# A change to a kernel

A Trainium2 kernel in Tile. Each change is traced through the code before it is run; then its result is given, and at the end why.

## The inputs

From the reference program:

~~~python
D_MODEL = 1024
BATCH = 1
SEQ = 2048
DEPTH = 1
DEC_BATCH = 8
DEC_SEQ = 1
PAST_LEN = 16384
PAGE_SIZE = 128
D_A = D_MODEL
H_A = 4
DH_A = D_A // H_A
CONV_W = 4
D_B = D_MODEL
G_B = 4
DG_B = D_B // G_B
CHUNK = 128
D_PLE = 256
EPS = 1e-6
IN_SPLITS = (2 * D_A, D_A, D_A, D_A, H_A, H_A, D_B, D_B, D_B, D_MODEL, D_MODEL)
N_IN = 5 * D_A + 2 * H_A + 3 * D_B + 2 * D_MODEL
kernel_name = 'hybrid_mlstm_chunkmlp_decode_step'
_drawn_inputs = setup_inputs
def setup_inputs(seed: int = 0) -> dict:
    key = jax.random.key(seed)
    ks = jax.random.split(key, 32)
    def nrm(k, shape, s):
        return jax.random.normal(k, shape, jnp.float32) * s
    b_gates = jnp.concatenate([
        nrm(ks[10], (DEPTH, H_A), 0.1),
        jnp.linspace(3.0, 6.0, H_A, dtype=jnp.float32)[None, :] + nrm(ks[11], (DEPTH, H_A), 0.1)], axis=-1)
    return {
        'x_prompt': nrm(ks[0], (BATCH, SEQ, D_MODEL), 1.0),
        'x_sample': nrm(ks[1], (DEC_BATCH, DEC_SEQ, D_MODEL), 1.0),
        'state_C': nrm(ks[2], (DEPTH, DEC_BATCH, H_A, DH_A, DH_A), DH_A ** -0.5),
        'state_n': nrm(ks[3], (DEPTH, DEC_BATCH, H_A, DH_A), DH_A ** -0.5),
        'state_m': nrm(ks[4], (DEPTH, DEC_BATCH, H_A), 1.0),
        'state_conv': nrm(ks[5], (DEPTH, DEC_BATCH, CONV_W - 1, 2 * D_A), 1.0),
        'p_prompt': nrm(ks[6], (DEPTH, BATCH, SEQ, D_PLE), 1.0),
        'p_sample': nrm(ks[7], (DEPTH, DEC_BATCH, DEC_SEQ, D_PLE), 1.0),
        'g_pre': 1.0 + nrm(ks[8], (DEPTH, D_MODEL), 0.01),
        'w_in': nrm(ks[9], (DEPTH, D_MODEL, N_IN), D_MODEL ** -0.5),
        'b_gates': b_gates,
        'conv_w': nrm(ks[12], (DEPTH, CONV_W, 2 * D_A), CONV_W ** -0.5),
        'conv_b': nrm(ks[13], (DEPTH, 2 * D_A), 0.01),
        'g_head': 1.0 + nrm(ks[14], (DEPTH, D_A), 0.01),
        'g_lnv': 1.0 + nrm(ks[15], (DEPTH, D_B), 0.01),
        'b_lnv': nrm(ks[16], (DEPTH, D_B), 0.01),
        'w_s': nrm(ks[17], (DEPTH, G_B, CHUNK, CHUNK), CHUNK ** -0.5),
        'b_s': 1.0 + nrm(ks[18], (DEPTH, G_B, CHUNK), 0.1),
        'w_pa': nrm(ks[19], (DEPTH, D_A, D_MODEL), D_A ** -0.5),
        'w_pb': nrm(ks[20], (DEPTH, D_B, D_MODEL), D_B ** -0.5),
        'w_out': nrm(ks[21], (DEPTH, D_MODEL, D_MODEL), D_MODEL ** -0.5),
        'g_post': 1.0 + nrm(ks[22], (DEPTH, D_MODEL), 0.01),
        'w_ple': nrm(ks[23], (DEPTH, D_PLE, D_MODEL), D_PLE ** -0.5),
        'w_ple_gate': nrm(ks[24], (DEPTH, D_MODEL, D_MODEL), D_MODEL ** -0.5),
        'g_ple': 1.0 + nrm(ks[25], (DEPTH, D_MODEL), 0.01),
    }
def setup_inputs(seed=0):
    import zlib
    import numpy as np
    out = dict(_drawn_inputs(seed))
    spreads = {}
    factors = {'g_pre': 3.068,
     'g_head': 157.601,
     'g_lnv': 121.122,
     'b_lnv': 114.766,
     'g_post': 132.468,
     'g_ple': 200.0,
     'conv_b': 8.0,
     'b_s': 4.024}
    for name, (base, spread) in spreads.items():
        noise = np.random.default_rng([zlib.crc32(name.encode()), seed]).standard_normal(out[name].shape)
        drawn = base * np.exp(spread * noise) if base else spread * noise
        out[name] = __import__('jax').numpy.asarray(drawn.astype(out[name].dtype))
    for name, factor in factors.items():
        out[name] = (out[name] * factor).astype(out[name].dtype)
    return out
~~~

## The kernel

This version passes the check below. Parts that the changes do not touch are left out, as marked.

~~~python
from contextlib import ExitStack
import concourse.bass as bass
import concourse.tile as tile
from concourse import mybir
from concourse._compat import with_exitstack
from concourse.masks import make_identity
F32 = mybir.dt.float32
F32R = mybir.dt.float32r
AF = mybir.ActivationFunctionType
ALU = mybir.AluOpType
AX = mybir.AxisListType
PSUM = bass.MemoryType.PSUM
P = 128
D = 1024
K = D // P
H = 4
DH = 256
DV = DH + 2
NB = 8
SEQ = 2048
CH = 128
TP = 512
NC = TP // CH
NP = SEQ // TP
NS = 8
TPS = TP + NS
EPS = 1e-6
NEG = -1.0e30
C_Q, C_K, C_V, C_O, C_ZA = 0, 1024, 2048, 3072, 4096
C_IG, C_FG = 5120, 5124
C_U, C_VB, C_ZB, C_GA, C_GB = 5128, 6152, 7176, 8200, 9224
class Src:
    def __init__(self, hi, lo):
        self.hi, self.lo = hi, lo
    def get(self, k, low, a, b):
        return (self.lo if low else self.hi)[k // 2][:, k % 2, a:b]
@with_exitstack
def tile_layer(ctx: ExitStack, tc: tile.TileContext, I, O):
    nc = tc.nc
    V, S, G, T = nc.vector, nc.scalar, nc.gpsimd, nc.tensor
    cp = ctx.enter_context(tc.tile_pool(name="const", bufs=1))
    hp = ctx.enter_context(tc.tile_pool(name="hT", bufs=8))
    pp = ctx.enter_context(tc.tile_pool(name="p4", bufs=24))
    wp = ctx.enter_context(tc.tile_pool(name="w", bufs=3))
    tp = ctx.enter_context(tc.tile_pool(name="t2", bufs=9))
    sp = ctx.enter_context(tc.tile_pool(name="small", bufs=2))
    pa = ctx.enter_context(tc.tile_pool(name="acc", bufs=8, space=PSUM))
    dp = ctx.enter_context(tc.tile_pool(name="scratch", bufs=1, space=bass.MemoryType.DRAM))
    def const(shape, name, dt=F32):
        return cp.tile(shape, dt, tag=name, name=name)
    def piece(shape, dt=F32, name="pc"):
        return pp.tile(shape, dt, tag="p4", name=name)
    def tmp(shape=(P, 524), name="tmp"):
        return tp.tile(list(shape), F32, tag="t2", name=name)
    def acc(shape=(P, 512), name="acc"):
        return pa.tile(list(shape), F32, tag="acc", name=name)
    def smp(shape=(P, 512), name="smp"):
        return pa.tile(list(shape), F32, tag="acc", name=name)
    def small(shape, name):
        return sp.tile(list(shape), F32, tag=name, name=name)
    def once(shape, name):
        return sp.tile(list(shape), F32, tag=name, name=name, bufs=1)
    def load(out, in_):
        nc.sync.dma_start(out=out, in_=in_)
    def store(out, in_):
        nc.sync.dma_start(out=out, in_=in_)
    def copy(out, in_, scale=None):
        if scale is None:
            S.activation(out, in_, AF.Copy)
        else:
            S.activation(out, in_, AF.Copy, scale=scale)
    def sub_hi(eng, lo, full, hi):
        eng.tensor_tensor(lo, full, hi.bitcast(F32), op=ALU.subtract)
    qa, qb, qc = [], [], []
    def advance(q):
        while q:
            try:
                next(q[0])
                return
            except StopIteration:
                q.pop(0)
    def pump():
        advance(qa)
        advance(qb)
        advance(qc)
    def drain(q):
        while q:
            advance(q)
# ... lines 89 to 99 left out
    bg = const([P, 8], "bg")
    wgraw = const([P, K, 8], "wgraw")
    wmT = const([P, H, P], "wmT")
    biasT = const([P, K, P], "biasT")
# ... lines 104 to 108 left out
    svd = dp.tile([NS, D], F32, tag="svd", name="svd")
    mds = [dp.tile([H, TP], F32, tag=f"md{i}", name=f"md{i}") for i in range(2)]
    def consts_vecs():
        vrow = tmp([104, P], "vrow")
        load(vrow[0:8, :], I["g_pre"].rearrange("o (k p) -> (o k) p", p=P))
        load(vrow[8:16, :], I["g_head"].rearrange("o (k p) -> (o k) p", p=P))
        load(vrow[16:24, :], I["g_lnv"].rearrange("o (k p) -> (o k) p", p=P))
        load(vrow[24:40, :], I["conv_b"].rearrange("o (k p) -> (o k) p", p=P))
        load(vrow[40:104, :], I["conv_w"].rearrange("o j (k p) -> (o j k) p", p=P))
        vps = smp()
        T.transpose(vps[:, 0:104], vrow[0:104, :], ident[0:104, 0:104])
        V.tensor_copy(vecs, vps[:, 0:104])
    def consts_a():
        load(bg, I["b_gates"][0].partition_broadcast(P))
        G.memset(ones, 1.0)
        G.memset(zrow, 0.0)
        G.memset(rows, 0.0)
        G.memset(mask, 0.0)
        G.affine_select(out=mask, in_=mask, compare_op=ALU.is_ge, fill=NEG, base=0,
                        pattern=[[1, P]], channel_multiplier=-1)
        G.memset(cext, 0.0)
        G.memset(halo, 0.0)
        G.memset(mcar, 0.0)
    def consts_b():
        wsr = tmp([P, H, P], "wsr")
        load(wsr, I["w_s"][0].rearrange("g t s -> t g s"))
        for g in range(H):
            G.affine_select(out=wsr[:, g, :], in_=wsr[:, g, :], compare_op=ALU.is_ge, fill=0.0, base=0,
                            pattern=[[-1, P]], channel_multiplier=1)
        blv = piece([P, D])
        load(blv, I["b_lnv"][0].partition_broadcast(P))
        bsr = tmp([1, H, P], "bsr")
        load(bsr, I["b_s"][0:1])
        yield
        yield
# ... lines 144 to 152 left out
                T.matmul(bps[:, j, :], blv[:, d * P:(d + 1) * P], wmT[:, d // 2, :], start=True, stop=False)
                T.matmul(bps[:, j, :], ones[0:1, :], bsr[0:1, d // 2, :], start=False, stop=True)
            V.tensor_copy(biasT[:, 4 * jj:4 * jj + 4, :], bps)
            yield
    def pow_rstd(out, ms):
        G.tensor_scalar(out, ms, EPS, None, op0=ALU.add)
        G.tensor_tensor(out, out, mhalf[0:out.shape[0], 0:out.shape[1]], op=ALU.pow)
    def sumsq(x, acc_out, n, scale):
        rws = x.shape[0]
        junk = tmp(name="junk")
        S.activation(junk[0:rws, 0:n], x, AF.Square, scale=scale, accum_out=acc_out)
    low = [G]
    def split_w(raw, shape, eng=None):
        hi = wp.tile([P] + shape, F32R, tag="whi", name="whi", bufs=2)
        lo = wp.tile([P] + shape, F32R, tag="wlo", name="wlo", bufs=2)
        copy(hi, raw)
        sub_hi(eng or low[0], lo, raw, hi)
        return hi, lo
    def wunit(w, k0, nk, c0, nw, extra=None, eng=None):
        ne = 0 if extra is None else 8
        raw = wp.tile([P, nk, nw + ne], F32, tag="wraw", name="wraw")
        load(raw[:, :, 0:nw], w[k0 * P:(k0 + nk) * P, c0:c0 + nw].rearrange("(k p) c -> p k c", p=P))
        if ne:
            G.tensor_copy(raw[:, :, nw:nw + ne], extra[:, k0:k0 + nk, :])
        return split_w(raw, [nk, nw + ne], eng)
    def segs(p):
        return [(0, 256), (256, TPS)] if p == 0 else [(0, TP)]
    def gemm_feat(w, c0, src, p):
        hi, lo = wunit(w, 0, K, c0, P)
        out = [(acc(), a, b) for a, b in segs(p)]
        for k in range(K):
            for wt, low in ((hi, 0), (hi, 1), (lo, 0)):
                for t, a, b in out:
                    T.matmul(t[:, 0:b - a], wt[:, k, :], src.get(k, low, a, b),
                             start=(k == 0 and wt is hi and not low), stop=(k == K - 1 and wt is lo))
        return [(t[:, 0:b - a], a, b) for t, a, b in out]
    def gemm_tok(w, c0, src, slhs, nk=K, extra=None, pre=None):
        n = 256 + (0 if extra is None else 8)
        if extra is None:
            out = [acc([P, 2, 256]) for _ in range(2)]
            tiles = [out[c // 2][:, c % 2, :] for c in range(NC)]
        else:
            out = None
            tiles = [acc([P, n]) for _ in range(NC)]
        so = smp([40, n]) if slhs is not None else None
        step = min(4, nk)
        if pre:
            for c in range(NC):
                for kk in range(nk):
                    hi, lo = pre[kk // step]
                    for xl, wt in ((0, hi), (0, lo), (1, hi)):
                        T.matmul(tiles[c], src.get(kk, xl, c * CH, (c + 1) * CH), wt[:, kk % step, :],
                                 start=(kk == 0 and not xl and wt is hi), stop=(kk == nk - 1 and xl == 1))
        for k0 in range(0, nk, step):
            hi, lo = pre[k0 // step] if pre else wunit(w, k0, step, c0, 256, extra)
            for c in range(NC) if not pre else ():
                for k in range(step):
                    kk = k0 + k
                    for xl, wt in ((0, hi), (0, lo), (1, hi)):
                        T.matmul(tiles[c], src.get(kk, xl, c * CH, (c + 1) * CH), wt[:, k, :],
                                 start=(kk == 0 and not xl and wt is hi and (c % 2 == 0 or out is None)),
                                 stop=(kk == nk - 1 and xl == 1 and (c % 2 == 1 or out is None)))
            if slhs is not None:
                for k in range(step):
                    kk = k0 + k
                    for wt in (hi, lo):
                        T.matmul(so, slhs[:, kk, :], wt[:, k, :],
                                 start=(kk == 0 and wt is hi), stop=(kk == nk - 1 and wt is lo))
            if k0 + step < nk:
                pump()
        return tiles, out, so
    def samp_sum(dst, so, c0=0, n=256):
        t = tmp(name="ssum")
        copy(t[0:NS, 0:n], so[32:40, c0:c0 + n])
        V.tensor_tensor(dst, so[0:NS, c0:c0 + n], t[0:NS, 0:n], op=ALU.add)
    def new_src(pool, tag):
        hi = [pool.tile([P, 2, TPS], F32R, tag=tag, name=f"{tag}h") for _ in range(4)]
        lo = [pool.tile([P, 2, TPS], F32R, tag=tag, name=f"{tag}l") for _ in range(4)]
        return Src(hi, lo)
    def samp_split(src, full, npc=4):
        for j in range(npc):
            hi, lo = src.hi[j][:, :, TP:TPS], src.lo[j][:, :, TP:TPS]
            copy(hi, full[:, 2 * j:2 * j + 2, :])
            sub_hi(V, lo, full[:, 2 * j:2 * j + 2, :], hi)
    def samp_lhs(src, npc=4, tag="slhs"):
        t = sp.tile([P, 2 * npc, 40], F32R, tag=tag, name=tag, bufs=1)
        V.memset(t.bitcast(F32), 0.0)
        for j in range(npc):
            V.tensor_copy(t[:, 2 * j:2 * j + 2, 0:8], src.hi[j][:, :, TP:TPS].bitcast(F32))
            V.tensor_copy(t[:, 2 * j:2 * j + 2, 32:40], src.lo[j][:, :, TP:TPS].bitcast(F32))
        return t
    def samp_T(dst, x, n):
        t = smp([P, n, NS])
        for k in range(n):
            T.transpose(t[:, k, :], x[0:NS, k * P:(k + 1) * P], ident[0:NS, 0:NS])
        V.tensor_copy(dst, t)
    def split_T(dst, t, kk, c):
        for i in range(2):
            j = 2 * kk + i
            hi = dst.hi[j][:, :, c * CH:(c + 1) * CH]
            copy(hi, t[:, 2 * i:2 * i + 2, :])
            sub_hi(V, dst.lo[j][:, :, c * CH:(c + 1) * CH], t[:, 2 * i:2 * i + 2, :], hi)
    def hprep(p, src):
        ss = small([P, NC + 1, 2], "hss")
        ms = small([P, NC + 1], "hms")
        rs = small([P, NC + 1], "hrs")
        gp = None
        for c in range(NC + (1 if p == 0 else 0)):
            n = P if c < NC else NS
            x = piece([P, D], name="x")
            load(x[0:n], I["x_prompt"][0, p * TP + c * CH:p * TP + (c + 1) * CH, :] if c < NC
                 else I["x_sample"][:, 0, :])
            if gp is None:
                gp = piece([P, D], name="gp")
                load(gp, I["g_pre"][0].partition_broadcast(P))
            for i in range(2):
                sumsq(x[0:n, i * 512:(i + 1) * 512], ss[0:n, c, i:i + 1], 512, 1.0 / 32.0)
            V.tensor_tensor(ms[0:n, c:c + 1], ss[0:n, c, 0:1], ss[0:n, c, 1:2], op=ALU.add)
            pow_rstd(rs[0:n, c:c + 1], ms[0:n, c:c + 1])
            V.scalar_tensor_tensor(x[0:n], x[0:n], rs[0:n, c:c + 1], gp[0:n], op0=ALU.mult, op1=ALU.mult)
            yield
            if c < NC:
                for kk in range(2):
                    t = smp([P, 4, P])
                    for k in range(4):
                        T.transpose(t[:, k, :], x[:, (4 * kk + k) * P:(4 * kk + k + 1) * P], ident)
                    split_T(src, t, kk, c)
            else:
                xt = once([P, K, NS], "xst")
                samp_T(xt, x, K)
                samp_split(src, xt)
            yield
    class Gates:
        pass
    def gates(p, tiles, so, gt):
        n = NC + (1 if p == 0 else 0)
        gs = small([P, NC + 1, 8], "gs")
# ... lines 290 to 299 left out
        V.tensor_scalar(z, e, 2.0, None, op0=ALU.add)
        V.reciprocal(z, z)
        V.tensor_tensor(z, z, e, op=ALU.mult)
        V.tensor_tensor(w, z, z, op=ALU.mult)
# ... lines 304 to 306 left out
        V.scalar_tensor_tensor(q, q, 1.0, z, op0=ALU.add, op1=ALU.mult)
        V.tensor_scalar(xf, xf, 0.0, None, op0=ALU.min)
# ... lines 309 to 318 left out
        for c in range(NC):
            sl = slice(c * CH, (c + 1) * CH)
            V.tensor_tensor_scan(fc[:, sl], ones[0:H, :], lfp[:, sl], 0.0, op0=ALU.mult, op1=ALU.add)
        V.tensor_tensor(rows[0:H, :], igp, fc, op=ALU.subtract)
        for c in range(NC):
            sl = slice(c * CH, (c + 1) * CH)
            last = (c + 1) * CH - 1
            V.tensor_tensor_scan(mm[:, sl], zrow, rows[0:H, sl], mc[:, c:c + 1], op0=ALU.add, op1=ALU.max)
            V.tensor_tensor(mc[:, c + 1:c + 2], fc[:, last:last + 1], mm[:, last:last + 1], op=ALU.add)
        V.tensor_copy(mcar, mc[:, NC:NC + 1])
        for c in range(NC):
            sl = slice(c * CH, (c + 1) * CH)
            V.tensor_scalar(rows[32:32 + H, sl], mm[:, sl], -1.0, mc[:, c:c + 1], op0=ALU.mult, op1=ALU.add)
        V.scalar_tensor_tensor(rows[64:64 + H, :], fc, -1.0, mm, op0=ALU.mult, op1=ALU.subtract)
        nm = tmp(name="gn")[0:H, 0:TP]
        V.tensor_scalar(nm, mm, -1.0, None, op0=ALU.mult)
        md = mds[p % 2]
        store(md, nm)
        dt = [piece([P, 2, TP], name="dt") for _ in range(2)]
        for i in range(2):
            load(dt[i], md[2 * i:2 * i + 2, :].partition_broadcast(P))
        gt.d = [dt[h // 2][:, h % 2, :] for h in range(H)]
        if p == 0:
            sm = once([NS, H], "smm")
            load(sm, I["state_m"][0])
            t, mn, ar = once([NS, H], "sgt"), once([NS, H], "smn"), once([NS, 3, H], "sar")
            V.tensor_tensor(t, gs[0:NS, NC, 4:8], sm, op=ALU.add)
# ... lines 346 to 364 left out
        at = small([P, NC, H], "at")
# ... lines 366 to 372 left out
        gt.fst = small([P, H, NC], "fst")
        S.activation(gt.fst, fps, AF.Exp)
        yield
        for h in range(H):
            d = gt.d[h]
            for c in range(NC):
                dc = d[:, c * CH:(c + 1) * CH]
                V.scalar_tensor_tensor(dc, dc, at[:, c, h:h + 1], mask, op0=ALU.add, op1=ALU.add)
            S.activation(d, d, AF.Exp)
            if h % 2:
                yield
    def conv(p, ct, src, dst, kscale):
        out = gemm_feat(I["w_in"][0], ct * P, src, p)
        raw, y, sg = tmp(name="raw"), tmp(name="y"), tmp(name="sg")
        G.tensor_copy(raw[:, 0:3], halo[:, ct, :])
        for t, a, b in out:
            copy(raw[:, 3 + a:3 + b], t)
        V.tensor_scalar(y[:, 0:TP], raw[:, 0:TP], convw[:, 0, ct:ct + 1], convb[:, ct:ct + 1],
                        op0=ALU.mult, op1=ALU.add)
        for j in range(1, 4):
            V.scalar_tensor_tensor(y[:, 0:TP], raw[:, j:j + TP], convw[:, j, ct:ct + 1], y[:, 0:TP],
                                   op0=ALU.mult, op1=ALU.add)
        G.tensor_copy(halo[:, ct, :], raw[:, TP:TP + 3])
        if p == 0:
            G.tensor_copy(sqk[:, ct, :], raw[:, 3 + TP:3 + TPS])
        S.activation(sg[:, 0:TP], y[:, 0:TP], AF.Sigmoid)
        if kscale is None:
            V.tensor_tensor(dst, y[:, 0:TP], sg[:, 0:TP], op=ALU.mult)
        else:
            V.scalar_tensor_tensor(dst, y[:, 0:TP], kscale, sg[:, 0:TP], op0=ALU.mult, op1=ALU.mult)
    def out_gate(p, ct, src, dst):
        so, sz = tmp(name="so"), tmp(name="sz")
        n = TPS if p == 0 else TP
        for t, a, b in gemm_feat(I["w_in"][0], C_O + ct * P, src, p):
            S.activation(so[:, a:b], t, AF.Sigmoid)
        pump()
        for t, a, b in gemm_feat(I["w_in"][0], C_ZA + ct * P, src, p):
            S.activation(sz[:, a:b], t, AF.Sigmoid)
            V.scalar_tensor_tensor(sz[:, a:b], t, ghead[:, ct:ct + 1], sz[:, a:b], op0=ALU.mult, op1=ALU.mult)
        G.tensor_tensor(dst, sz[:, 0:TP], so[:, 0:TP], op=ALU.mult)
        if p == 0:
            V.tensor_tensor(sgate[:, ct, :], sz[:, TP:TPS], so[:, TP:TPS], op=ALU.mult)
        pump()
    def split_to(hi, lo, full, eng):
        copy(hi, full)
        sub_hi(eng, lo, full, hi)
    def attention(h, q, k, g, v, gt, ya):
        vh, vl = v
        def split_c():
            hi = tp.tile([P, 2, DV], F32R, tag="t2", name="ch")
            lo = tp.tile([P, 2, DV], F32R, tag="t2", name="cl")
            split_to(hi, lo, cext[:, h], V)
            return hi, lo
        def mm3(out, terms):
            n = len(terms)
            for i, (a, b) in enumerate(terms):
                T.matmul(out, a, b, start=(i == 0), stop=(i == n - 1))
        sps = smp([P, NC, CH])
        for c in range(NC):
            for kt in range(2):
                sl = slice(c * CH, (c + 1) * CH)
                T.matmul(sps[:, c, :], k[:, kt, sl], q[:, kt, sl], start=(kt == 0), stop=(kt == 1))
        kh, kl = piece([P, NC, DH], F32R, "kwh"), piece([P, NC, DH], F32R, "kwl")
        for cc in range(NC // 2):
            kps = smp([P, 2, DH])
            for c in range(2):
                for kt in range(2):
                    c0 = (2 * cc + c) * CH
                    T.transpose(kps[:, c, kt * P:(kt + 1) * P], k[:, kt, c0:c0 + CH], ident)
            for c in range(2):
                cg = 2 * cc + c
# ... lines 444 to 449 left out
        sh, sl_ = (tp.tile([P, TP], F32R, tag="t2", name=nm) for nm in ("sdh", "sdl"))
        split_to(sh, sl_, sd, V)
        qh, ql = piece([P, 2, TP], F32R, "qh"), piece([P, 2, TP], F32R, "ql")
        split_to(qh, ql, q, V)
        ch, cl = split_c()
        yield
        num = piece([P, NC, DV], name="num")
        ss = small([P, NC], "ass")
        for c in range(NC):
            sl = slice(c * CH, (c + 1) * CH)
            p1 = smp([P, DV])
            mm3(p1, [(sh[:, sl], vh[:, c, :]), (sh[:, sl], vl[:, c, :]), (sl_[:, sl], vh[:, c, :])])
            copy(num[:, c, :], p1)
            cur = ch, cl
# ... lines 464 to 469 left out
            p2 = smp([P, DV])
            mm3(p2, [(x[:, kt, sl], y[:, kt, :]) for x, y in ((qh, cur[0]), (ql, cur[0]), (qh, cur[1]))
                     for kt in range(2)])
            V.scalar_tensor_tensor(num[:, c, :], p2, gt.wt[:, c, h:h + 1], num[:, c, :], op0=ALU.mult, op1=ALU.add)
            sumsq(num[:, c, 0:DH], ss[:, c:c + 1], DH, 1.0 / 16.0)
            if c < NC - 1:
                ch, cl = split_c()
# ... lines 477 to 482 left out
        V.tensor_tensor(u, rc, rc, op=ALU.mult)
        V.tensor_tensor(u, u, ss, op=ALU.mult)
        pow_rstd(ab, u)
        V.tensor_tensor(rc, rc, ab, op=ALU.mult)
# ... lines 487 to 497 left out
    class BranchA:
        pass
    def v_unit(A, h, pre=None):
        p = A.p
        tiles, pairs, so = gemm_tok(I["w_in"][0], C_V + h * DH, A.src, A.slhs, extra=wgraw if h == 0 else None,
# ... lines 503 to 520 left out
    def branch_start(p, src, pre=None):
        A = BranchA()
        A.p, A.src, A.gt, A.v = p, src, Gates(), []
        A.slhs = samp_lhs(src) if p == 0 else None
        v_unit(A, 0, pre)
        return A
    def branch_a(A):
        p, src, gt, vs = A.p, A.src, A.gt, A.v
        ya = Src([], [])
# ... lines 530 to 566 left out
    def sample_conv_state(st):
        store(O["conv_sample"][0, :, 0:2, :], I["state_conv"][0, :, 1:3, :])
        src = I["state_conv"][0].rearrange("b j c -> (b j) c")
# ... lines 570 to 574 left out
        for i in range(4):
# ... lines 576 to 579 left out
            yield
    def sample_head(h, st, gt, ya):
        def half(x):
            return x.rearrange("p (i k) b -> p i k b", i=2)[:, :, 2 * h:2 * h + 2, :]
        hd = slice(h * DH, (h + 1) * DH)
        vb, cs = [], []
        def load_state(i):
            c = piece([P, 2, 2, DH], name="cs")
            for b in range(2):
                load(c[:, b], I["state_C"][0, 2 * i + b, h].rearrange("(t p) v -> p t v", p=P))
            cs.append(c)
            if i % 2 == 0:
                v = piece([P, 4, DH], name="vb")
                load(v, svd[2 * i:2 * i + 4, hd].partition_broadcast(P))
                vb.append(v)
        def update_state(i):
            for b in range(2):
                bb = 2 * i + b
                copy(cs[i][:, b], cs[i][:, b], scale=gt.sb[:, 0, h, bb:bb + 1])
                for kt in range(2):
                    V.scalar_tensor_tensor(cs[i][:, b, kt, :], vb[i // 2][:, bb % 4, :], kd[:, kt, bb:bb + 1],
                                           cs[i][:, b, kt, :], op0=ALU.mult, op1=ALU.add)
                store(O["C_sample"][0, bb, h].rearrange("(t p) v -> p t v", p=P), cs[i][:, b])
# ... lines 603 to 623 left out
        V.tensor_tensor(y, y, t, op=ALU.mult)
# ... lines 625 to 634 left out
        V.tensor_tensor(nn, nn, kd, op=ALU.add)
        V.tensor_tensor(pr, nn, qs, op=ALU.mult)
# ... lines 637 to 649 left out
        ab, rc, ss = small([NS, 1], "sab"), small([NS, 1], "src"), small([NS, 1], "sss")
# ... lines 651 to 657 left out
        for i in range(4):
# ... lines 659 to 662 left out
            for b in range(2):
                bb = 2 * i + b
                for kt in range(2):
                    T.matmul(hps, qm[:, kt, bb, :], cs[i][:, b, kt, :], start=(bb == 0 and kt == 0),
                             stop=(bb == NS - 1 and kt == 1))
            if i < 3:
                yield
        hs = tmp([NS, DH], "hs")
        V.tensor_scalar(hs, hps, rc, None, op0=ALU.mult)
        sumsq(hs, ss, DH, 1.0 / 16.0)
        pow_rstd(ab, ss)
        V.tensor_scalar(hs, hs, ab, None, op0=ALU.mult)
        yield
        yt = small([P, 2, NS], "syt")
        samp_T(yt, hs, 2)
        V.tensor_tensor(yt, yt, sgate[:, 2 * h:2 * h + 2, :], op=ALU.mult)
        hi, lo = ya.hi[h][:, :, TP:TPS], ya.lo[h][:, :, TP:TPS]
        copy(hi, yt)
        sub_hi(V, lo, yt, hi)
        yield
    def b_norm(p, src, slhs):
        xh = [piece([P, NC, 256], name="xh") for _ in range(4)]
        st = small([P, NC + 1, 4, 6], "bst")
        mv = small([P, NC + 1, 2], "bmv")
        rs = small([P, NC + 1], "brs")
        xs = [tmp([NS, 512], "xs") for _ in range(2)] if p == 0 else None
        for u in range(4):
            tiles, pairs, so = gemm_tok(I["w_in"][0], C_VB + u * 256, src, slhs)
            for i in range(2):
                copy(xh[u][:, 2 * i:2 * i + 2, :], pairs[i])
# ... lines 693 to 707 left out
        if p == 0:
            sm = once([P, K, NS], "smix")
            qc.append(sample_b(xs, st, mv, rs, sm))
        return xh, sm
    def sample_b(xs, st, mv, rs, sm):
        V.bn_aggr(mv[0:NS, NC, :], st[0:NS, NC].rearrange("p u s -> p (u s)"))
        pow_rstd(rs[0:NS, NC:NC + 1], mv[0:NS, NC, 1:2])
        w0 = once([P, 2, H], "w0")
        load(w0[:, 0, :], I["w_s"][0, :, 0, 0].partition_broadcast(P))
        load(w0[:, 1, :], I["b_s"][0, :, 0].partition_broadcast(P))
        for i in range(2):
            cs = slice(i * 512, (i + 1) * 512)
            gl, bl = tmp([NS, 512], "gl"), tmp([NS, 512], "bl")
            load(gl, I["g_lnv"][0, cs].partition_broadcast(NS))
            load(bl, I["b_lnv"][0, cs].partition_broadcast(NS))
            x = xs[i]
            V.tensor_scalar(x, x, mv[0:NS, NC, 0:1], rs[0:NS, NC:NC + 1], op0=ALU.subtract, op1=ALU.mult)
            V.tensor_tensor(x, x, gl, op=ALU.mult)
            V.tensor_tensor(x, x, bl, op=ALU.add)
            store(O["chunk_v_sample"][0, :, 0, cs], x)
        yield
        for i in range(2):
            samp_T(sm[:, 4 * i:4 * i + 4, :], xs[i], 4)
        for g in range(H):
            V.tensor_scalar(sm[:, 2 * g:2 * g + 2, :], sm[:, 2 * g:2 * g + 2, :], w0[:, 0, g:g + 1],
                            w0[:, 1, g:g + 1], op0=ALU.mult, op1=ALU.add)
        yield
    def b_gate(p, src, xh, sm, yb):
        w = I["w_in"][0]
        n = TPS if p == 0 else TP
        for j in range(K):
            gb = tmp(name="gb")
            for t, a, b in gemm_feat(w, C_ZB + j * P, src, p):
                S.activation(gb[:, a:b], t, AF.Sigmoid)
                V.tensor_tensor(gb[:, a:b], t, gb[:, a:b], op=ALU.mult)
            pump()
            for t, a, b in gemm_feat(w, C_U + j * P, src, p):
                V.tensor_tensor(gb[:, a:b], t, gb[:, a:b], op=ALU.mult)
            pump()
            mps = smp([P, NC, CH])
            for c in range(NC):
                T.matmul(mps[:, c, :], xh[j // 2][:, c, (j % 2) * P:(j % 2 + 1) * P], wmT[:, j // 2, :],
                         start=True, stop=True)
            y = tmp(name="yb")
            V.scalar_tensor_tensor(y[:, 0:TP].rearrange("p (c t) -> p c t", c=NC), mps, glnv[:, j:j + 1],
                                   biasT[:, j, :].unsqueeze(1).broadcast_to([P, NC, CH]),
                                   op0=ALU.mult, op1=ALU.add)
            if p == 0:
                V.tensor_copy(y[:, TP:TPS], sm[:, j, :])
            G.tensor_tensor(y[:, 0:n], y[:, 0:n], gb[:, 0:n], op=ALU.mult)
            split_to(yb.hi[j // 2][:, j % 2, 0:n], yb.lo[j // 2][:, j % 2, 0:n], y[:, 0:n], V)
    def merge_a(p, src, ya):
        ma = [piece([P, 2, TPS], name="ma") for _ in range(4)]
        for e in range(K):
            sa = tmp(name="sa")
            for t, a, b in gemm_feat(I["w_in"][0], C_GA + e * P, src, p):
                S.activation(sa[:, a:b], t, AF.Sigmoid)
            for t, a, b in gemm_feat(I["w_pa"][0], e * P, ya, p):
                V.tensor_tensor(ma[e // 2][:, e % 2, a:b], t, sa[:, a:b], op=ALU.mult)
            pump()
        return ma
    def merge_b(p, src, yb, ma, mg):
        n = TPS if p == 0 else TP
        for e in range(K):
            sb = tmp(name="sbm")
            for t, a, b in gemm_feat(I["w_in"][0], C_GB + e * P, src, p):
                S.activation(sb[:, a:b], t, AF.Sigmoid)
            for t, a, b in gemm_feat(I["w_pb"][0], e * P, yb, p):
                V.tensor_tensor(sb[:, a:b], t, sb[:, a:b], op=ALU.mult)
            G.tensor_tensor(sb[:, 0:n], sb[:, 0:n], ma[e // 2][:, e % 2, 0:n], op=ALU.add)
            split_to(mg.hi[e // 2][:, e % 2, 0:n], mg.lo[e // 2][:, e % 2, 0:n], sb[:, 0:n], V)
            pump()
    def rms_tail(ss, rs, n):
        ms = small([P, NC + 1], "oms")
        V.tensor_reduce(ms[:, 0:NC], ss[:, 0:NC, :], axis=AX.X, op=ALU.add)
        pow_rstd(rs[:, 0:NC], ms[:, 0:NC])
        if n > NC:
            V.tensor_reduce(ms[0:NS, NC:], ss[0:NS, NC:, :], axis=AX.X, op=ALU.add)
            pow_rstd(rs[0:NS, NC:], ms[0:NS, NC:])
    def tok_norm(w, src, slhs, gam, dst, ss, u, nk=K):
        cs = slice(u * 256, (u + 1) * 256)
        tiles, pairs, so = gemm_tok(w, u * 256, src, slhs, nk)
        for c in range(NC):
            sumsq(tiles[c], ss[:, c, u:u + 1], 256, 1.0 / 32.0)
            V.tensor_tensor(dst[c][:, cs], tiles[c], gam[:, cs], op=ALU.mult)
        if so is not None:
            samp_sum(dst[NC][0:NS, cs], so)
            sumsq(dst[NC][0:NS, cs], ss[0:NS, NC, u:u + 1], 256, 1.0 / 32.0)
            V.tensor_tensor(dst[NC][0:NS, cs], dst[NC][0:NS, cs], gam[0:NS, cs], op=ALU.mult)
    def pprep(p, pt):
        n = NC + (1 if p == 0 else 0)
        pr = []
        for c in range(n):
            m = P if c < NC else NS
            t = tmp([P, 256], "prow")
            load(t[0:m], I["p_prompt"][0, 0, p * TP + c * CH:p * TP + (c + 1) * CH, :] if c < NC
                 else I["p_sample"][0, :, 0, :])
            pr.append(t)
        yield
        for c in range(n):
            if c < NC:
                t = smp([P, 2, P])
                for k in range(2):
                    T.transpose(t[:, k, :], pr[c][:, k * P:(k + 1) * P], ident)
                hi = pt.hi[0][:, :, c * CH:(c + 1) * CH]
                copy(hi, t)
                sub_hi(V, pt.lo[0][:, :, c * CH:(c + 1) * CH], t, hi)
            else:
                f = once([P, 2, NS], "pst")
                samp_T(f, pr[c], 2)
                samp_split(pt, f, 1)
            yield
    def out_phase(p, mg, pt, mid):
        n = NC + (1 if p == 0 else 0)
        ss, rs = small([P, NC + 1, 4], "oss"), small([P, NC + 1], "ors")
        sl = samp_lhs(mg) if p == 0 else None
        x1 = [piece([P, D], name="x1") for _ in range(n)]
        gpost = piece([P, D], name="gpost")
        load(gpost, I["g_post"][0].partition_broadcast(P))
        ss2, rs2 = small([P, NC + 1, 4], "oss2"), small([P, NC + 1], "ors2")
        pg = [piece([P, D], name="pg") for _ in range(n)]
        gple = piece([P, D], name="gple")
        load(gple, I["g_ple"][0].partition_broadcast(P))
        sl2 = samp_lhs(pt, 1, "slhp") if p == 0 else None
        late = p == NP - 1
        for u in range(4):
            tok_norm(I["w_out"][0], mg, sl, gpost, x1, ss, u)
            pump()
            if not late:
                tok_norm(I["w_ple"][0], pt, sl2, gple, pg, ss2, u, 2)
        rms_tail(ss, rs, n)
        for c in range(n):
            m = P if c < NC else NS
            for i in range(2):
                cs = slice(i * 512, (i + 1) * 512)
                xr = tmp([P, 512], "xr")
                load(xr[0:m], I["x_prompt"][0, p * TP + c * CH:p * TP + (c + 1) * CH, cs] if c < NC
                     else I["x_sample"][:, 0, cs])
                V.scalar_tensor_tensor(x1[c][0:m, cs], x1[c][0:m, cs], rs[0:m, c:c + 1], xr[0:m],
                                       op0=ALU.mult, op1=ALU.add)
        if late:
            for u in range(4):
                tok_norm(I["w_ple"][0], pt, sl2, gple, pg, ss2, u, 2)
        rms_tail(ss2, rs2, n)
        drain(qb)
        nxt = mid()
        xt = new_src(pp, "p4")
        for c in range(n):
            if c < NC:
                for kk in range(2):
                    t = smp([P, 4, P])
                    for k in range(4):
                        T.transpose(t[:, k, :], x1[c][:, (4 * kk + k) * P:(4 * kk + k + 1) * P], ident)
                    split_T(xt, t, kk, c)
            else:
                f = once([P, K, NS], "xst")
                samp_T(f, x1[c], K)
                samp_split(xt, f)
        sl3 = samp_lhs(xt) if p == 0 else None
        for u in range(4):
            cs = slice(u * 256, (u + 1) * 256)
            tiles, pairs, so = gemm_tok(I["w_ple_gate"][0], u * 256, xt, sl3)
            for i in range(2):
                sg = tmp([P, 2, 256], "osg")
                S.activation(sg, pairs[i], AF.Sigmoid)
                for j in range(2):
                    c = 2 * i + j
                    V.scalar_tensor_tensor(sg[:, j, :], sg[:, j, :], rs2[:, c:c + 1], pg[c][:, cs],
                                           op0=ALU.mult, op1=ALU.mult)
                    V.tensor_tensor(x1[c][:, cs], x1[c][:, cs], sg[:, j, :], op=ALU.add)
                    if p == NP - 1:
                        store(O["y_prompt"][0, p * TP + c * CH:p * TP + (c + 1) * CH, cs], x1[c][:, cs])
            if so is not None:
                sg = tmp([P, 256], "osg")
                samp_sum(sg[0:NS], so)
                S.activation(sg[0:NS], sg[0:NS], AF.Sigmoid)
                V.scalar_tensor_tensor(sg[0:NS], sg[0:NS], rs2[0:NS, NC:], pg[NC][0:NS, cs],
                                       op0=ALU.mult, op1=ALU.mult)
                V.tensor_tensor(x1[NC][0:NS, cs], x1[NC][0:NS, cs], sg[0:NS], op=ALU.add)
            pump()
        if p < NP - 1:
            for c in range(NC):
                store(O["y_prompt"][0, p * TP + c * CH:p * TP + (c + 1) * CH, :], x1[c])
        if p == 0:
            store(O["y_sample"][:, 0, :], x1[NC][0:NS])
        return nxt
    src = new_src(hp, "hT")
    load(wgraw, I["w_in"][0, :, C_IG:C_IG + 8].rearrange("(k p) c -> p k c", p=P))
    for i, _ in enumerate(hprep(0, src)):
        if i == 0:
            pre = [wunit(I["w_in"][0], k0, 4, C_V, 256, wgraw, V) for k0 in (0, 4)]
        if i == 5:
            consts_a()
            consts_vecs()
    A = branch_start(0, src, pre)
    for p in range(NP):
        low[0] = G
        ya = branch_a(A)
        low[0] = V
        xh, sm = b_norm(p, src, A.slhs)
        yb = new_src(pp, "p4")
        b_gate(p, src, xh, sm, yb)
        drain(qa)
        drain(qb)
        drain(qc)
        if p == NP - 1:
            final_state()
        ma = merge_a(p, src, ya)
        mg = new_src(pp, "p4")
        pt = Src([piece([P, 2, TPS], F32R, "pth")], [piece([P, 2, TPS], F32R, "ptl")])
        qc.append(pprep(p, pt))
        merge_b(p, src, yb, ma, mg)
        drain(qc)
        if p + 1 < NP:
# ... lines 922 to 924 left out
        A = out_phase(p, mg, pt, lambda: branch_start(p + 1, src) if p + 1 < NP else None)
_INS = ["x_prompt", "x_sample", "state_C", "state_n", "state_m", "state_conv", "p_prompt", "p_sample",
        "g_pre", "w_in", "b_gates", "conv_w", "conv_b", "g_head", "g_lnv", "b_lnv", "w_s", "b_s",
        "w_pa", "w_pb", "w_out", "g_post", "w_ple", "w_ple_gate", "g_ple"]
_OUTS = [("y_prompt", (1, SEQ, D)), ("y_sample", (NS, 1, D)), ("C_prompt", (1, 1, H, DH, DH)),
         ("n_prompt", (1, 1, H, DH)), ("m_prompt", (1, 1, H)), ("conv_prompt", (1, 1, 3, 2 * D)),
         ("C_sample", (1, NS, H, DH, DH)), ("n_sample", (1, NS, H, DH)), ("m_sample", (1, NS, H)),
         ("conv_sample", (1, NS, 3, 2 * D)), ("chunk_v_sample", (1, NS, 1, D))]
def kernel(**inputs):
# ... lines 934 to 938 left out
    for name in _INS:
        a = _np.ascontiguousarray(inputs[name])
        arrays[f"in_{name}"] = a
        ins[name] = nc.dram_tensor(f"in_{name}", a.shape, mybir.dt.from_np(a.dtype), kind="ExternalInput").ap()
    for name, shape in _OUTS:
        outs[name] = nc.dram_tensor(f"out_{name}", shape, F32, kind="ExternalOutput").ap()
    with tile.TileContext(nc) as tc:
        tile_layer(tc, ins, outs)
    r = _run(nc, [arrays], core_ids=[0])
    return tuple(r.results[0][f"out_{name}"] for name, _ in _OUTS)
~~~

## The check

Each version is built for the chip and then run in the instruction-level simulator with its race detector on. The run must end, and the outputs must be finite and agree with the reference within bounds. A version can fail by a data race, a semaphore race, a deadlock, NaN or inf, wrong values, a read of memory that it has not written, or a refusal by the build. The simulator fills memory that was never written with NaN and refuses most reads of bytes that still belong to an earlier tile. Tile gives a tile its slot at its first write; tiles of one tag take their slots in the order in which the code first writes them, while other ready work may be reordered; a deadlock over slots is found when the kernel is built.

## Change 1, to the kernel above

~~~diff
--- before.py
+++ after.py
@@ -40,8 +40,8 @@
     V, S, G, T = nc.vector, nc.scalar, nc.gpsimd, nc.tensor
     cp = ctx.enter_context(tc.tile_pool(name="const", bufs=1))
     hp = ctx.enter_context(tc.tile_pool(name="hT", bufs=8))
-    pp = ctx.enter_context(tc.tile_pool(name="p4", bufs=24))
-    wp = ctx.enter_context(tc.tile_pool(name="w", bufs=3))
+    pp = ctx.enter_context(tc.tile_pool(name="p4", bufs=23))
+    wp = ctx.enter_context(tc.tile_pool(name="w", bufs=2))
     tp = ctx.enter_context(tc.tile_pool(name="t2", bufs=9))
     sp = ctx.enter_context(tc.tile_pool(name="small", bufs=2))
     pa = ctx.enter_context(tc.tile_pool(name="acc", bufs=8, space=PSUM))
@@ -162,23 +162,32 @@
         junk = tmp(name="junk")
         S.activation(junk[0:rws, 0:n], x, AF.Square, scale=scale, accum_out=acc_out)
     low = [G]
-    def split_w(raw, shape, eng=None):
-        hi = wp.tile([P] + shape, F32R, tag="whi", name="whi", bufs=2)
-        lo = wp.tile([P] + shape, F32R, tag="wlo", name="wlo", bufs=2)
+    def split_w(raw, eng=None):
+        shape = [P, raw.shape[1], raw.shape[2]]
+        hi = wp.tile(shape, F32R, tag="whi", name="whi")
+        lo = wp.tile(shape, F32R, tag="wlo", name="wlo")
         copy(hi, raw)
         sub_hi(eng or low[0], lo, raw, hi)
         return hi, lo
-    def wunit(w, k0, nk, c0, nw, extra=None, eng=None):
+    def wload(w, nk, c0, extra=None):
         ne = 0 if extra is None else 8
-        raw = wp.tile([P, nk, nw + ne], F32, tag="wraw", name="wraw")
-        load(raw[:, :, 0:nw], w[k0 * P:(k0 + nk) * P, c0:c0 + nw].rearrange("(k p) c -> p k c", p=P))
+        raw = wp.tile([P, nk, 256 + ne], F32, tag="wraw", name="wraw")
+        load(raw[:, :, 0:256], w[0:nk * P, c0:c0 + 256].rearrange("(k p) c -> p k c", p=P))
         if ne:
-            G.tensor_copy(raw[:, :, nw:nw + ne], extra[:, k0:k0 + nk, :])
-        return split_w(raw, [nk, nw + ne], eng)
+            G.tensor_copy(raw[:, :, 256:264], extra)
+        return raw
+    pairs_of = {}
+    def wcol(name, base, ct):
+        if ct % 2 == 0:
+            pairs_of[name, base] = wload(I[name][0], K, base + ct * P)
+            raw = pairs_of[name, base]
+        else:
+            raw = pairs_of.pop((name, base))
+        return split_w(raw[:, :, (ct % 2) * P:(ct % 2 + 1) * P])
     def segs(p):
         return [(0, 256), (256, TPS)] if p == 0 else [(0, TP)]
-    def gemm_feat(w, c0, src, p):
-        hi, lo = wunit(w, 0, K, c0, P)
+    def gemm_feat(name, base, ct, src, p):
+        hi, lo = wcol(name, base, ct)
         out = [(acc(), a, b) for a, b in segs(p)]
         for k in range(K):
             for wt, low in ((hi, 0), (hi, 1), (lo, 0)):
@@ -203,8 +212,9 @@
                     for xl, wt in ((0, hi), (0, lo), (1, hi)):
                         T.matmul(tiles[c], src.get(kk, xl, c * CH, (c + 1) * CH), wt[:, kk % step, :],
                                  start=(kk == 0 and not xl and wt is hi), stop=(kk == nk - 1 and xl == 1))
+        raw = None if pre else wload(w, nk, c0, extra)
         for k0 in range(0, nk, step):
-            hi, lo = pre[k0 // step] if pre else wunit(w, k0, step, c0, 256, extra)
+            hi, lo = pre[k0 // step] if pre else split_w(raw[:, k0:k0 + step, :])
             for c in range(NC) if not pre else ():
                 for k in range(step):
                     kk = k0 + k
@@ -382,7 +392,7 @@
             if h % 2:
                 yield
     def conv(p, ct, src, dst, kscale):
-        out = gemm_feat(I["w_in"][0], ct * P, src, p)
+        out = gemm_feat("w_in", C_Q, ct, src, p)
         raw, y, sg = tmp(name="raw"), tmp(name="y"), tmp(name="sg")
         G.tensor_copy(raw[:, 0:3], halo[:, ct, :])
         for t, a, b in out:
@@ -403,10 +413,10 @@
     def out_gate(p, ct, src, dst):
         so, sz = tmp(name="so"), tmp(name="sz")
         n = TPS if p == 0 else TP
-        for t, a, b in gemm_feat(I["w_in"][0], C_O + ct * P, src, p):
+        for t, a, b in gemm_feat("w_in", C_O, ct, src, p):
             S.activation(so[:, a:b], t, AF.Sigmoid)
         pump()
-        for t, a, b in gemm_feat(I["w_in"][0], C_ZA + ct * P, src, p):
+        for t, a, b in gemm_feat("w_in", C_ZA, ct, src, p):
             S.activation(sz[:, a:b], t, AF.Sigmoid)
             V.scalar_tensor_tensor(sz[:, a:b], t, ghead[:, ct:ct + 1], sz[:, a:b], op0=ALU.mult, op1=ALU.mult)
         G.tensor_tensor(dst, sz[:, 0:TP], so[:, 0:TP], op=ALU.mult)
@@ -733,15 +743,14 @@
                             w0[:, 1, g:g + 1], op0=ALU.mult, op1=ALU.add)
         yield
     def b_gate(p, src, xh, sm, yb):
-        w = I["w_in"][0]
         n = TPS if p == 0 else TP
         for j in range(K):
             gb = tmp(name="gb")
-            for t, a, b in gemm_feat(w, C_ZB + j * P, src, p):
+            for t, a, b in gemm_feat("w_in", C_ZB, j, src, p):
                 S.activation(gb[:, a:b], t, AF.Sigmoid)
                 V.tensor_tensor(gb[:, a:b], t, gb[:, a:b], op=ALU.mult)
             pump()
-            for t, a, b in gemm_feat(w, C_U + j * P, src, p):
+            for t, a, b in gemm_feat("w_in", C_U, j, src, p):
                 V.tensor_tensor(gb[:, a:b], t, gb[:, a:b], op=ALU.mult)
             pump()
             mps = smp([P, NC, CH])
@@ -760,9 +769,9 @@
         ma = [piece([P, 2, TPS], name="ma") for _ in range(4)]
         for e in range(K):
             sa = tmp(name="sa")
-            for t, a, b in gemm_feat(I["w_in"][0], C_GA + e * P, src, p):
+            for t, a, b in gemm_feat("w_in", C_GA, e, src, p):
                 S.activation(sa[:, a:b], t, AF.Sigmoid)
-            for t, a, b in gemm_feat(I["w_pa"][0], e * P, ya, p):
+            for t, a, b in gemm_feat("w_pa", 0, e, ya, p):
                 V.tensor_tensor(ma[e // 2][:, e % 2, a:b], t, sa[:, a:b], op=ALU.mult)
             pump()
         return ma
@@ -770,9 +779,9 @@
         n = TPS if p == 0 else TP
         for e in range(K):
             sb = tmp(name="sbm")
-            for t, a, b in gemm_feat(I["w_in"][0], C_GB + e * P, src, p):
+            for t, a, b in gemm_feat("w_in", C_GB, e, src, p):
                 S.activation(sb[:, a:b], t, AF.Sigmoid)
-            for t, a, b in gemm_feat(I["w_pb"][0], e * P, yb, p):
+            for t, a, b in gemm_feat("w_pb", 0, e, yb, p):
                 V.tensor_tensor(sb[:, a:b], t, sb[:, a:b], op=ALU.mult)
             G.tensor_tensor(sb[:, 0:n], sb[:, 0:n], ma[e // 2][:, e % 2, 0:n], op=ALU.add)
             split_to(mg.hi[e // 2][:, e % 2, 0:n], mg.lo[e // 2][:, e % 2, 0:n], sb[:, 0:n], V)
@@ -786,14 +795,16 @@
             pow_rstd(rs[0:NS, NC:], ms[0:NS, NC:])
     def tok_norm(w, src, slhs, gam, dst, ss, u, nk=K):
         cs = slice(u * 256, (u + 1) * 256)
+        gm = tmp([P, 256], "gm")
+        load(gm, I[gam][0, cs].partition_broadcast(P))
         tiles, pairs, so = gemm_tok(w, u * 256, src, slhs, nk)
         for c in range(NC):
             sumsq(tiles[c], ss[:, c, u:u + 1], 256, 1.0 / 32.0)
-            V.tensor_tensor(dst[c][:, cs], tiles[c], gam[:, cs], op=ALU.mult)
+            V.tensor_tensor(dst[c][:, cs], tiles[c], gm, op=ALU.mult)
         if so is not None:
             samp_sum(dst[NC][0:NS, cs], so)
             sumsq(dst[NC][0:NS, cs], ss[0:NS, NC, u:u + 1], 256, 1.0 / 32.0)
-            V.tensor_tensor(dst[NC][0:NS, cs], dst[NC][0:NS, cs], gam[0:NS, cs], op=ALU.mult)
+            V.tensor_tensor(dst[NC][0:NS, cs], dst[NC][0:NS, cs], gm[0:NS], op=ALU.mult)
     def pprep(p, pt):
         n = NC + (1 if p == 0 else 0)
         pr = []
@@ -822,19 +833,15 @@
         ss, rs = small([P, NC + 1, 4], "oss"), small([P, NC + 1], "ors")
         sl = samp_lhs(mg) if p == 0 else None
         x1 = [piece([P, D], name="x1") for _ in range(n)]
-        gpost = piece([P, D], name="gpost")
-        load(gpost, I["g_post"][0].partition_broadcast(P))
         ss2, rs2 = small([P, NC + 1, 4], "oss2"), small([P, NC + 1], "ors2")
         pg = [piece([P, D], name="pg") for _ in range(n)]
-        gple = piece([P, D], name="gple")
-        load(gple, I["g_ple"][0].partition_broadcast(P))
         sl2 = samp_lhs(pt, 1, "slhp") if p == 0 else None
         late = p == NP - 1
         for u in range(4):
-            tok_norm(I["w_out"][0], mg, sl, gpost, x1, ss, u)
+            tok_norm(I["w_out"][0], mg, sl, "g_post", x1, ss, u)
             pump()
             if not late:
-                tok_norm(I["w_ple"][0], pt, sl2, gple, pg, ss2, u, 2)
+                tok_norm(I["w_ple"][0], pt, sl2, "g_ple", pg, ss2, u, 2)
         rms_tail(ss, rs, n)
         for c in range(n):
             m = P if c < NC else NS
@@ -847,7 +854,7 @@
                                        op0=ALU.mult, op1=ALU.add)
         if late:
             for u in range(4):
-                tok_norm(I["w_ple"][0], pt, sl2, gple, pg, ss2, u, 2)
+                tok_norm(I["w_ple"][0], pt, sl2, "g_ple", pg, ss2, u, 2)
         rms_tail(ss2, rs2, n)
         drain(qb)
         nxt = mid()
@@ -895,7 +902,8 @@
     load(wgraw, I["w_in"][0, :, C_IG:C_IG + 8].rearrange("(k p) c -> p k c", p=P))
     for i, _ in enumerate(hprep(0, src)):
         if i == 0:
-            pre = [wunit(I["w_in"][0], k0, 4, C_V, 256, wgraw, V) for k0 in (0, 4)]
+            raw = wload(I["w_in"][0], K, C_V, wgraw)
+            pre = [split_w(raw[:, k0:k0 + 4, :], V) for k0 in (0, 4)]
         if i == 5:
             consts_a()
             consts_vecs()
~~~

### Trace

1. The hunks in order.
- Pools: `p4` goes from 24 to 23 slots, and pool `w` from 3 to 2, so `wraw` has 2 slots.
- `split_w` takes its shape from the AP. `whi` and `wlo` stay at 2 slots.
- `wunit` becomes `wload`, which loads all `nk` k-tiles by 256 columns. `wcol` keeps the raw tile in `pairs_of` from an even `ct` to the next odd one.
- `gemm_feat` takes name, base and ct.
- `gemm_tok` loads one raw tile and splits it twice.
- The callers conv, out_gate, b_gate, merge_a and merge_b change their arguments.
- `tok_norm` loads a `gm` slice (tag `t2`) in place of the `gpost` and `gple` pieces.
- The prologue builds `pre` from one raw tile.

2. Shapes and columns. For `gemm_feat("w_in", C_ZB, j, ...)` at j=0, `wload` reads columns `7176 : 7432`, and half 0 gives 7176..7303. At j=1 the popped tile gives half 1, columns 7304..7431, which equals the old `C_ZB + 1*P`. At j=6 the load starts at 7176+768=7944, and j=7 takes 8072..8199, ending where C_GA begins. For `w_pa` with base 0 and e=7, the columns are 896..1023. `raw[:, :, 128:256]` has shape [128, 8, 128], so `hi` is [128, 8, 128], matching `wt[:, k, :]`. The columns are right.

3. `gemm_tok`. With nk=8, step is 4, and `raw[:, 0:4, :]` then `raw[:, 4:8, :]` are the same rows as the old k0=0 and k0=4 units. With nk=2 the raw tile is [128, 2, 256] and there is one split. With `extra`, `G.tensor_copy(raw[:, :, 256:264], extra)` copies all 8 k-tiles of `wgraw`, SBUF to SBUF, both [128, 8, 8]. The split then has width 264, matching `n = 256 + 8`. The start and stop flags are untouched, so the two groups that share a bank still have one start on the even chunk. With `pre`, `raw` is None and is not read, because the conditional expression takes `pre[...]`.

4. Prologue. `wgraw` is loaded before the loop, so its bytes exist before the copy. Two splits fill both `whi` and `wlo` slots, as the two `wunit` calls did. The matmuls of `branch_start` release them. `V` is still the engine passed for the subtraction.

5. Can two `wraw` slots deadlock? A raw tile is now held from the even call to the odd one. In b_gate at j=0, ZB takes slot 0 and U takes slot 1. At j=1 the ZB odd split is the last reader of slot 0, and the U odd split the last of slot 1. At j=2, ZB's load waits for a reader written earlier in the code. The last trip, j=7, pops both keys. merge_a (GA with w_pa) and merge_b (GB with w_pb) run the same pattern, with at most two held. A third `wload` between even and odd would be fatal: its `whi` would be first written before the odd split's `whi`, while its load waits on that odd split.

6. Could a pump insert a third load? Of the pumped candidates, the printed lines of hprep, pprep, sample_b, attention and sample_head hold no `gemm_*` or `wload` call; they use `tmp`, `piece`, `small` and PSUM tiles. `gates` takes finished `tiles` as arguments. The printed b_gate and merge loops therefore see only their own two loads. `gemm_tok` holds one slot over its inner `pump()`.

7. branch_a. Lines 530 to 566 are left out, and they fix the order of conv, out_gate and v_unit. out_gate holds C_O and C_ZA from even to odd, so a v_unit or conv between them would block. Conv uses one key, `("w_in", C_Q)`, for ct 0..15, so it needs each even ct followed directly by its odd partner. The printed lines do not show the order. No fault can be stated from them.

8. `p4` with 23 slots, at out_phase p=0. `mg` takes 8, `pt` 2, `x1` 5 and `pg` 5, which is 20. If the pumped next hprep is live, `gp` and one `x` make 22. The old count with `gpost` and `gple` was 24, exactly the old limit, so the cut of one slot is less than the two tiles removed. After `mid()`, `mg` and `pt` are no longer read, and x1 5, pg 5 and xt 8 make 18, plus the next branch's pieces.

9. `p4` elsewhere. In merge_a, `ya` 8, `yb` 8 and `ma` 4 make 20. At e=6 of merge_b, `yb` 8, `mg` 8, `pt` 2 and the last `ma` make 19. In b_gate at j=6, `ya` 8, one `xh` and `yb` 8 make 17, and a sample_head adds 4 `cs` and 2 `vb`, reaching 23 if all overlap. That still fits. The pieces of the branch_a phase are partly left out and cannot be counted.

10. `gm` in `t2` (9 slots). `I[gam][0, cs].partition_broadcast(P)` gives [128, 256], the form sample_b prints for `g_lnv`. The DMA writes all 128 partitions before `V.tensor_tensor(dst[c][:, cs], tiles[c], gm, ...)`, and Tile makes that wait. The operands are one PSUM input and one SBUF input, legal for VectorE: the Trainium skill's PSUM page allows at most one tensor input from PSUM. During its life `gm` coexists with `junk` and `ssum` tiles, each short-lived, and `qc` was drained before out_phase. Nine slots suffice. The sample row uses `gm[0:NS]`, starting at partition 0 like its partner.

11. Values of the gain. At u=3, cs is 768..1023, the same slice as the old `gam[:, cs]`, under names present in `_INS`. The late branch passes "g_ple" too. No use of the removed `gpost`, `gple` or `wunit` remains in the printed lines.

12. Space. Before, `wraw` was 3 × 4224 = 12672 B; now it is 2 × 8448 = 16896 B, which is +4224. One `p4` slot of 2 × 520 × 4 = 4160 B goes. The net growth is 64 B per partition, and `gm` at 1024 B fits a 2096 B `t2` slot. The total cannot be formed with declarations left out; the growth is small.

13. Weighing. No certain fault appears in the printed code. The residual risks are a slot cycle on `wraw` in branch_a, then `p4` pressure there, then the 64 B. The riskiest new access is the odd-`ct` read of a raw tile kept in `pairs_of`; in the printed loops it is closed by `raw = pairs_of.pop((name, base))`, reached with only two loads outstanding. The forecast is a pass, with deadlock as the main alternative.

Verdict before the run: it passes the check (chance of passing: 73 in 100).

### Result

The version passed the check.

## Why change 1 passed

A near version deadlocked:

~~~text
DeadlockException: Deadlock detected!
Tile slhs_9259 (needed by I-9260, InstMemset from kernel.py::249) is waiting for a slot of tag 'slhs' (without tag= or offset=, a tile's tag is its name) of pool 'small' (bufs=1); all of that tag's slots are held by slhs_8028.
Tile x_8354 (needed by I-8355, InstDMACopy from kernel.py::64) is waiting for a slot of tag 'p4' of pool 'p4' (bufs=23); all of that tag's slots are held by gp_8128, gple_8052, gpost_8043, p4h_7027, p4h_7028, p4h_7029, p4h_7030, p4l_7031, p4l_7032, p4l_7033, p4l_7034, pg_8047, pg_8048, pg_8049, pg_8050, pg_8051, pth_7035, ptl_7036, x1_8038, x1_8039, x1_8040, x1_8041, x1_8042.
[cut]
~~~

From that version to this one:

~~~diff
--- before.py
+++ after.py
@@ -796,12 +796,14 @@
     def tok_norm(w, src, slhs, gam, dst, ss, u, nk=K):
         cs = slice(u * 256, (u + 1) * 256)
+        gm = tmp([P, 256], "gm")
+        load(gm, I[gam][0, cs].partition_broadcast(P))
         tiles, pairs, so = gemm_tok(w, u * 256, src, slhs, nk)
         for c in range(NC):
             sumsq(tiles[c], ss[:, c, u:u + 1], 256, 1.0 / 32.0)
-            V.tensor_tensor(dst[c][:, cs], tiles[c], gam[:, cs], op=ALU.mult)
+            V.tensor_tensor(dst[c][:, cs], tiles[c], gm, op=ALU.mult)
         if so is not None:
             samp_sum(dst[NC][0:NS, cs], so)
             sumsq(dst[NC][0:NS, cs], ss[0:NS, NC, u:u + 1], 256, 1.0 / 32.0)
-            V.tensor_tensor(dst[NC][0:NS, cs], dst[NC][0:NS, cs], gam[0:NS, cs], op=ALU.mult)
+            V.tensor_tensor(dst[NC][0:NS, cs], dst[NC][0:NS, cs], gm[0:NS], op=ALU.mult)
     def pprep(p, pt):
         n = NC + (1 if p == 0 else 0)
@@ -832,17 +834,13 @@
         sl = samp_lhs(mg) if p == 0 else None
         x1 = [piece([P, D], name="x1") for _ in range(n)]
-        gpost = piece([P, D], name="gpost")
-        load(gpost, I["g_post"][0].partition_broadcast(P))
         ss2, rs2 = small([P, NC + 1, 4], "oss2"), small([P, NC + 1], "ors2")
         pg = [piece([P, D], name="pg") for _ in range(n)]
-        gple = piece([P, D], name="gple")
-        load(gple, I["g_ple"][0].partition_broadcast(P))
         sl2 = samp_lhs(pt, 1, "slhp") if p == 0 else None
         late = p == NP - 1
         for u in range(4):
-            tok_norm(I["w_out"][0], mg, sl, gpost, x1, ss, u)
+            tok_norm(I["w_out"][0], mg, sl, "g_post", x1, ss, u)
             pump()
             if not late:
-                tok_norm(I["w_ple"][0], pt, sl2, gple, pg, ss2, u, 2)
+                tok_norm(I["w_ple"][0], pt, sl2, "g_ple", pg, ss2, u, 2)
         rms_tail(ss, rs, n)
         for c in range(n):
@@ -857,5 +855,5 @@
         if late:
             for u in range(4):
-                tok_norm(I["w_ple"][0], pt, sl2, gple, pg, ss2, u, 2)
+                tok_norm(I["w_ple"][0], pt, sl2, "g_ple", pg, ss2, u, 2)
         rms_tail(ss2, rs2, n)
         drain(qb)
~~~

The likeliest place to break is the cut of `p4` from 24 to 23 while `out_phase` runs at p=0 with a pumped `hprep`. Live there are `mg` 8, `pt` 2, `x1` 5, `pg` 5 and `gp` 1, together 21, plus at least one `x`. Two more long-lived pieces would need 24.

The near version shows it. It kept `gpost` and `gple`, and the message lists exactly 23 holders: `gple_8052`, `gpost_8043`, `gp_8128`, eight `p4h`/`p4l`, five `pg`, five `x1`, `pth_7035` and `ptl_7036`. `x_8354` waits for a slot. The holders' last readers all come later in the code: those of `mg`, `pt`, `gpost` and `gple` in later `tok_norm` calls, those of `x1` and `pg` in the rest of `out_phase`, and those of `gp` in the waiting `hprep` itself. Likely the later `tok_norm` calls cannot proceed because tiles of a shared tag are first written in code order, after the waiting `hprep`. The message is cut, so that part of the cycle is not shown. `slhs_9259` waiting on `slhs_8028` is likely the same stall seen further on.

Here `load(gm, I[gam][0, cs].partition_broadcast(P))` puts the gain in a `t2` tile that lives for one call, so the two pieces are gone and 22 of 23 slots are needed with one `x`. In the kernel before the change, 24 slots covered both pieces. The deciding rule, slots given at first write in code order, is the builder's, as the check states it.

On a chip. No chip run of this version is shown, and a pass in the simulator leaves that open.

The trace in hindsight. The forecast was right. Step 8 decided it: its 20, 22 and 24 recount correctly, and the near run's 23 holders plus the waiting `x` match its old count of 24. Step 7's "it needs each even ct followed directly by its odd partner" holds among `conv`'s own calls, since another even `ct` would overwrite the one key. Read as a bar on every other load it overstates: with one raw tile held, the second `wraw` slot is free, so a complete `gemm_tok` load could stand between. Step 7 rested on left-out lines and said so; the pumped `hprep` of step 8 is queued in left-out lines, and `gp_8128` in the near run bears it out. The build settles the open doubts on a `wraw` cycle in `branch_a`, on its `p4` count and on the 64 B of growth. No second fault was named.

To carry over. When a pool loses a slot because long-lived tiles moved elsewhere, count that tag at the phase where a pumped generator for the next pass adds its own tiles, and compare the tiles removed with the slots removed.
